# A change to a kernel

A Trainium2 kernel in raw Bass. Each change is traced through the code before it is run; then its result is given, and at the end why.

## The inputs

From the reference program:

~~~python
D_MODEL = 1024
BATCH = 1
SEQ = 512
DEPTH = 2
DEC_BATCH = 8
DEC_SEQ = 8
PAST_LEN = 4096
PAGE_SIZE = 128
H_RET = 4
DK_RET = D_MODEL // 8
DV_RET = D_MODEL // 4
D_RET_QK = H_RET * DK_RET
D_RET_V = H_RET * DV_RET
RET_CHUNK = 128
ROPE_BASE = 10000.0
D_LRU = D_MODEL
N_LRU_BLOCKS = 8
LRU_BLOCK = D_LRU // N_LRU_BLOCKS
CONV_W = 4
RG_C = 8.0
D_FF = 4 * D_MODEL
NORM_EPS = 1e-6
GN_EPS = 1e-5
D_IN = 2 * D_RET_QK + 2 * D_RET_V + 2 * D_LRU + 2 * D_MODEL
kernel_name = 'hybrid_retention_rglru_adaln_step'
_drawn_inputs = setup_inputs
def setup_inputs(seed: int = 0) -> dict:
    key = jax.random.key(seed)
    ks = jax.random.split(key, 32)
    f32 = jnp.float32
    def nrm(k, shape, scale):
        return jax.random.normal(k, shape, f32) * scale
    u = jax.random.uniform(ks[20], (DEPTH, D_LRU), f32, 0.9, 0.999)
    a0 = u ** (1.0 / RG_C)
    lru_lambda = jnp.log(a0) - jnp.log1p(-a0)
    return {
        'x_prompt': nrm(ks[0], (BATCH, SEQ, D_MODEL), 1.0),
        'x_sample': nrm(ks[1], (DEC_BATCH, DEC_SEQ, D_MODEL), 1.0),
        'c_prompt': nrm(ks[2], (BATCH, D_MODEL), 1.0),
        'c_sample': nrm(ks[3], (DEC_BATCH, D_MODEL), 1.0),
        'state_ret': nrm(ks[4], (DEPTH, DEC_BATCH, H_RET, DK_RET, DV_RET), 0.5),
        'state_lru': nrm(ks[5], (DEPTH, DEC_BATCH, D_LRU), 0.5),
        'state_conv': nrm(ks[6], (DEPTH, DEC_BATCH, CONV_W - 1, D_LRU), 1.0),
        'w_ada': nrm(ks[7], (DEPTH, D_MODEL, 6 * D_MODEL), 0.5 * D_MODEL ** -0.5),
        'b_ada': nrm(ks[8], (DEPTH, 6 * D_MODEL), 0.01),
        'norm1_g': 1.0 + nrm(ks[9], (DEPTH, D_MODEL), 0.02),
        'norm2_g': 1.0 + nrm(ks[10], (DEPTH, D_MODEL), 0.02),
        'w_in': nrm(ks[11], (DEPTH, D_MODEL, D_IN), D_MODEL ** -0.5),
        'w_proj_ret': nrm(ks[12], (DEPTH, D_RET_V, D_MODEL), D_RET_V ** -0.5),
        'w_proj_lru': nrm(ks[13], (DEPTH, D_LRU, D_MODEL), D_LRU ** -0.5),
        'w_out': nrm(ks[14], (DEPTH, D_MODEL, D_MODEL), D_MODEL ** -0.5),
        'conv_w': nrm(ks[15], (DEPTH, CONV_W, D_LRU), CONV_W ** -0.5),
        'conv_b': nrm(ks[16], (DEPTH, D_LRU), 0.01),
        'w_rg_a': nrm(ks[17], (DEPTH, N_LRU_BLOCKS, LRU_BLOCK, LRU_BLOCK), LRU_BLOCK ** -0.5),
        'b_rg_a': nrm(ks[18], (DEPTH, D_LRU), 0.01),
        'w_rg_x': nrm(ks[19], (DEPTH, N_LRU_BLOCKS, LRU_BLOCK, LRU_BLOCK), LRU_BLOCK ** -0.5),
        'b_rg_x': nrm(ks[21], (DEPTH, D_LRU), 0.01),
        'lru_lambda': lru_lambda,
        'w_mlp1': nrm(ks[22], (DEPTH, D_MODEL, D_FF), D_MODEL ** -0.5),
        'w_mlp2': nrm(ks[23], (DEPTH, D_FF, D_MODEL), D_FF ** -0.5),
        'final_g': 1.0 + nrm(ks[24], (D_MODEL,), 0.02),
    }
def setup_inputs(seed=0):
    import zlib
    import numpy as np
    out = dict(_drawn_inputs(seed))
    spreads = {}
    factors = {'norm2_g': 4.523, 'b_rg_a': 38.392, 'b_rg_x': 8.0, 'final_g': 8.224}
    for name, (base, spread) in spreads.items():
        noise = np.random.default_rng([zlib.crc32(name.encode()), seed]).standard_normal(out[name].shape)
        drawn = base * np.exp(spread * noise) if base else spread * noise
        out[name] = __import__('jax').numpy.asarray(drawn.astype(out[name].dtype))
    for name, factor in factors.items():
        out[name] = (out[name] * factor).astype(out[name].dtype)
    return out
~~~

## The kernel

This version passes the check below. Parts that the changes do not touch are left out, as marked.

~~~python
from contextlib import ExitStack
import numpy as np
import concourse.bass as bass
from concourse import mybir
F32 = mybir.dt.float32
F32R = mybir.dt.float32r
ALU = mybir.AluOpType
ACT = mybir.ActivationFunctionType
DM, SEQ, DEPTH, DB, DS, PAST = 1024, 512, 2, 8, 8, 4096
HEADS, DK, DV, CHUNK = 4, 128, 256, 128
GELU_CUBE = 0.044715
NORM_EPS, GN_EPS, DEC_W = 1e-6, 1e-5, 4
KT = DM // 128
COLS = 32
HALVES = 64
HALF_P, HALF_S = SEQ // 2, DB * DS // 2
HALF = HALF_P + HALF_S
TOK = 2 * HALF
GROUPS = 1 + DB
ADA_COLS = 6 * DM
ADA_GROUPS = ADA_COLS // 512
ADA_PROLOGUE = 4
# ... lines 23 to 35 left out
AT_MA, AT_G, AT_XL, AT_GL, _, AT_MB, AT_LRU, AT_OUT = (16 + 8 * n for n in range(8))
# ... lines 37 to 52 left out
        self.eng, self.sem, self.base, self.n = eng, sem, base, 0
# ... lines 54 to 65 left out
def build(nc, stream, ada_in, x_in, c_in, small_in, fg_in, h0_in, conv_in, wrg_in, state_in, const_in,
          y_out, ret_p_out, lru_out, conv_out, ret_s_out):
    ctx = ExitStack()
    with ctx:
# ... lines 70 to 84 left out
        h_hi = place("h_hi", [128, KT, TOK], F32R)
# ... lines 86 to 91 left out
        tmp = place("tmp", [128, 8, TOK])
        side = place("side", [128, 2, 672])
        v_tok = place("v_tok", [128, SEQ // 128, DM], F32, offs["tmp"])
# ... lines 95 to 100 left out
        first_raw = [ada_raw] + [[place(f"first_raw{g}_{q}", [128, 1024], F32, offs[home] + q * 4096) for q in range(4)]
                                 for g, home in ((1, "b_hi"), (2, "b_lo"), (3, "h_lo"), (4, "h_hi"))]
        x_part = place("x_part", [128, 2, NB_S], F32, offs["side"] + 4096)
        on_p = place("on_p", [128, 2, DV], F32, offs["tmp"] + 4 * 4096)
# ... lines 105 to 112 left out
        wrg = place("wrg", [128, 2, 256])
        taps = place("taps", [128, STRIP])
        o_lo = place("o_lo", [128, KT, TOK], F32R, offs["tmp"])
# ... lines 116 to 122 left out
        fg = place("fg", [128, KT])
        lru_c = place("lru_c", [128, DEPTH * KT, GROUPS])
        conv_c = place("conv_c", [128, DEPTH * KT, GROUPS, 3])
        ada = place("ada", [128, 6 * KT, GROUPS])
# ... lines 127 to 155 left out
        def sem(name):
            return ctx.enter_context(nc.semaphore(name))
# ... lines 158 to 160 left out
        params_loaded, setup_act, setup_dve = sem("params_loaded"), sem("setup_act"), sem("setup_dve")
# ... lines 162 to 165 left out
        first_loaded = [ada_loaded] + [[sem(f"first_loaded{g}_{n}") for n in range(4)] for g in range(1, ADA_PROLOGUE + 1)]
# ... lines 167 to 170 left out
        rstd_ready, xn_ready, h_rounded, h_ready = sem("rstd_ready"), sem("xn_ready"), sem("h_rounded"), sem("h_ready")
# ... lines 172 to 179 left out
        s_mv_ready, s_gstd_ready, s_chain, s_on_ready = sem("s_mv_ready"), sem("s_gstd_ready"), sem("s_chain"), sem("s_on_ready")
        s_turned, s_o_t_ready = sem("s_turned"), sem("s_o_t_ready")
        g_sig, g_gated, g_rounded, o_split = sem("g_sig"), sem("g_gated"), sem("g_rounded"), sem("o_split")
        ret_mixed = sem("ret_mixed")
        conv_chain, conv_kept = sem("conv_chain"), sem("conv_kept")
        wrg_loaded = [sem(f"wrg_loaded{n}") for n in range(2)]
        gates_ready, gates_read, r_ready, a_ready, e_ready, e_root = sem("gates_ready"), sem("gates_read"), sem("r_ready"), sem("a_ready"), sem("e_ready"), sem("e_root")
        lru_chain, cube_ready, gelu_tanh, gelu_ready = (
            sem("lru_chain"), sem("cube_ready"), sem("gelu_tanh"), sem("gelu_ready"))
        lru_u_ready, scans_done, y_ready, y_rounded = sem("lru_u_ready"), sem("scans_done"), sem("y_ready"), sem("y_rounded")
        mb_sig, m_ready, m_rounded, m_split = sem("mb_sig"), sem("m_ready"), sem("m_rounded"), sem("m_split")
        gate_chain, x_mixed, x_mlp = sem("gate_chain"), sem("x_mixed"), sem("x_mlp")
        u_ready, u_rounded, u_split = sem("u_ready"), sem("u_rounded"), sem("u_split")
        half_done, x_last, last_chain = sem("half_done"), sem("x_last"), sem("last_chain")
        y_done, y_rest, stored, waited = sem("y_done"), sem("y_rest"), sem("stored"), sem("waited")
        scaled, s_scaled, spread, spread_kept = sem("scaled"), sem("s_scaled"), sem("spread"), sem("spread_kept")
        c_cleared, strip_ready, hist_ready = sem("c_cleared"), sem("strip_ready"), sem("hist_ready")
        def carry(eng):
            eng.sem_inc(waited, 1)
        start_at_1 = {
            "dve": (x_mlp, x_mixed, qk_ready, conv_kept, lru_u_ready, scans_done, y_ready, gelu_ready, s_ready),
            "act": (o_t_ready, s_o_t_ready, gates_read, state_stored[0], state_stored[1], ret_p_stored),
            "pe": (o_ready, s_o_ready),
            "pool": (o_split,),
        }
        std, rstd = qk[:, 0, 0:HALF], qk[:, 0, HALF:TOK]
# ... lines 206 to 208 left out
        def tmp_s(n):
            return samples(tmp) if n % 2 else h_s[:].rearrange("p k (a c) -> p k a c", a=2)
        def by_sample(tile):
            return samples(tile).rearrange("p k a (b t) -> p k a b t", t=DS)
        def to_samples(rows):
            return rows[:, :, 1:GROUPS].rearrange("p k (a b) -> p k a b", a=2).unsqueeze(4).to_broadcast([128, KT, 2, DB // 2, DS])
        def half_cols(h):
            return slice(h * HALF, (h + 1) * HALF)
        def last_std(h):
            return qk[:, 2, 2 * h * PART:(2 * h + 1) * PART]
        def last_rstd(h):
            return qk[:, 2, (2 * h + 1) * PART:(2 * h + 2) * PART]
        def strips_of_half(tile):
            return tile.rearrange("p (q c) -> p q c", q=STRIPS)
        def column(tile, m):
            return tile[:, m:m + 1, 0:1].rearrange("p o a -> p (o a)")
        def halves(row):
            return row.rearrange("p (a b) -> p a b", a=2)
        def lru_rows(m):
            return [lru_t[:, q, :] for q in (m % 2, 2 + m % 2, 4 + m % 2, 6, 7)]
        block = ctx.enter_context(nc.Block())
        @block.sync
        def _(sp):
            def load(t, slot):
                sp.dma_start(raw[:, slot, :], stream[bass.ds(t, 1)].rearrange("o p n -> (o p) n")).then_inc(raw_loaded[slot], 16)
            def load_range(lay, first, count):
                with sp.Fori(0, count // 4) as i:
                    for j in range(4):
                        sp.wait_ge(l_split, lay * LAYER_TILES + i * 4 + (first + j + 1))
                        load(lay * LAYER_TILES + i * 4 + (first + j + 4), j)
            def load_ada(n, before):
                for j in range(4):
                    sp.wait_ge(ada_used, before * 4 + j + 1)
                    sp.dma_start(ada_raw[j][:], ada_in[n * 4 + j]).then_inc(ada_loaded[j], 16)
            def load_into(n, slots, loaded):
                for j in range(4):
                    sp.dma_start(slots[j][:], ada_in[n * 4 + j]).then_inc(loaded[j], 16)
            def load_step(lay, t):
                sp.wait_ge(l_split, lay * LAYER_TILES + (t + 1))
                if t >= AT_V:
                    sp.wait_ge(tile_done, lay * LAYER_TILES + (t + 1))
                load(lay * LAYER_TILES + (t + 4), t % 4)
            for n in range(ADA_PROLOGUE):
                load_into(n, first_raw[n], first_loaded[n])
# ... lines 253 to 258 stand in the diff
                        load_step(lay, t)
                        if t % 2 == 1 and t < 9:
                            n = ADA_PROLOGUE + t // 2
                            load_ada(n, n - 1)
                else:
                    load_range(lay, 0, AT_V)
                    for t in range(AT_V, AT_MA):
                        load_step(lay, t)
                load_range(lay, AT_MA, AT_OUT + 4 - AT_MA)
                n = ADA_JOINT[2 * lay + 1]
                sp.wait_ge(m_split, lay * KT + KT)
                load_ada(n, n - 1 - 3 * lay)
                load_into(n + 1, two_raw, two_loaded)
                load_into(n + 2, first_raw[1], first_loaded[1])
                load_into(n + 3, first_raw[2], first_loaded[2])
                load_range(lay, AT_OUT + 4, 4)
                if lay == 0:
                    for qt in range(QUARTERS):
                        for t in range(16):
                            sp.wait_ge(l_split, qt * 16 + (AT_MLP + t + 1))
# ... lines 279 to 282 left out
                            if qt == QUARTERS - 1 and t == 10:
                                load_into(ADA_JOINT[2] + 2, first_raw[4], first_loaded[4])
                                load_into(ADA_JOINT[2] + 3, first_raw[3], first_loaded[3])
# ... lines 286 to 289 left out
            for h, m in ((0, 0), (0, 2), (0, 4), (1, 2), (1, 6)):
                if h or m < 4:
                    sp.wait_ge(y_done, 3 + m + 2 if h else min(m + 2, 3))
                if not h and m:
                    sp.wait_ge(y_rest, m - 1)
                sp.dma_start(y_out[:, h, m:m + 2, :], y_half[:, h, m:m + 2, :]).then_inc(stored, 16)
        @block.scalar
        def _(act):
# ... lines 298 to 300 left out
            act.dma_start(tmp[:, 0, 0:KT * GROUPS], c_in).then_inc(c_loaded, 16)
            act.dma_start(small[:], small_in).then_inc(small_loaded, 16)
            act.dma_start(const[:, 0:NFIRST], const_in[:, 0:NFIRST]).then_inc(const_loaded, 16)
            act.dma_start(x[:], x_in).then_inc(x_loaded, 16)
            for t in range(2):
                act.dma_start(raw[:, t, :], stream[t]).then_inc(raw_loaded[t], 16)
            act.wait_ge(c_loaded, 16)
            c_raw, c_sig, c_silu = (tmp[:, n, 0:KT * GROUPS] for n in range(3))
            A(c_sig, c_raw, ACT.Sigmoid).then_inc(setup_act, 1)
            act.wait_ge(small_loaded, 16)
            lam = small[:, :, S_LAM:S_LAM + KT]
            e_abs, e_neg = tmp[:, 3, 0:16].rearrange("p (l k) -> p l k", l=2), tmp[:, 4, 0:16]
# ... lines 313 to 322 stand in the diff
                A(weight_h[:, j % 2, :], raw[:, (j + 2) % 4, :], ACT.Copy).then_inc(h_split, 1)
            def copied(lay, off, i, j):
                act.wait_ge(acc_free, lay * LAYER_TILES + i * 4 + (off + j + 3))
            def ada_row_out(p):
                act.wait_ge(ada_used, p * 8 + 8)
                A(ada_row[:], misc[:, 2 + p % 2, :], ACT.Copy).then_inc(ada_copied, 1)
            def ada_sum_out(p):
                act.wait_ge(ada_turned, p + 1)
                act.wait_ge(ada_ready, p + 2)
                pair = misc[:, 2 + p % 2, 0:384].rearrange("p (q c) -> p q c", q=4)[:, :, 0:2 * PAIR].rearrange("p q (g c) -> p g q c", g=2)
                A(ada_sum[:].rearrange("p (g q) c -> p g q c", g=2), pair[:, :, :, 0:GROUPS], ACT.Copy).then_inc(ada_out_ready, 1)
            def square_last(n):
                act.wait_ge(squares_ready, n + 1)
                A(qk[:, 1, :], x[:, KT - 1, :], ACT.Square).then_inc(act_squares, 1)
            def norm_std(n):
                act.wait_ge(mean_ready, n + 1)
                A(std, misc[:, 0, 0:HALF], ACT.Sqrt, bias=eps_n[:]).then_inc(std_ready, 1)
            def scale_tile(m, scale):
                A(prompt(one(tmp, m)), prompt(one(x, m)), ACT.Identity, scale=column(scale, m)).then_inc(scaled, 1)
            def load_root_table():
                A(gstd[:, 0:1], eps_n[:], ACT.Sqrt)
            def high(n, shift_at):
# ... lines 345 to 352 stand in the diff
                square_last(n)
                scale_tile(KT - 1, scale)
                norm_std(n)
                ada_row_out(group // 2)
                ada_sum_out(group // 2)
                act.wait_ge(ada_ready, NORM_SHIFT[n] + 2)
                if n == 2:
                    act.wait_ge(ada_used, (group + 3) * 4)
                high(n, shift_at)
                ada_row_out(group // 2 + 1)
            for lay in range(DEPTH):
                if lay == 0:
# ... lines 365 to 379 stand in the diff
                else:
                    joint(2, scale1, 0)
                def ada_between(t):
                    if lay == 1 and t == 2:
                        ada_sum_out(ADA_JOINT[2] // 2 + 1)
                    if lay == 0 and 2 <= t < 10:
                        p = (ADA_PROLOGUE + (t - 2) // 2) // 2
                        if t % 4 == 0:
                            ada_row_out(p)
                        elif t % 4 == 1:
                            ada_sum_out(p)
# ... lines 391 to 400 left out
                def o_evac(i, c, n):
                    act.wait_ge(on_turned, n + 1)
                    dst = o_t[:, bass.ds(i * 4, 4), (c // 2) * HALF + (c % 2) * CHUNK:(c // 2) * HALF + (c % 2) * CHUNK + CHUNK]
                    A(dst, misc[:, 3, :].rearrange("p (c d) -> p c d", c=4), ACT.Copy).then_inc(o_t_ready, 1)
# ... lines 405 to 429 left out
                def round_gated(m):
                    act.wait_ge(g_gated, lay * 8 + m + 1)
                    A(one(b_hi, m), one(tmp, m), ACT.Copy).then_inc(g_rounded, 1)
                for i in range(2):
                    for j in range(4):
# ... lines 435 to 443 left out
                        A(one(tmp, zero + m), acc[j % 2][:, :, 0:HALF], ACT.Sigmoid).then_inc(g_sig, 1)
# ... lines 445 to 474 left out
                def gate_tanh(m):
# ... lines 476 to 481 left out
                    act.dma_start(wrg[:, slot, :], wrg_in[lm + 2]).then_inc(wrg_loaded[slot], 16)
# ... lines 483 to 516 left out
                with act.Fori(0, 2) as i:
                    for j in range(4):
# ... lines 519 to 521 left out
                        A(one(tmp, m), acc[j % 2][:, :, 0:HALF], ACT.Sigmoid).then_inc(mb_sig, 1)
                        A(one(b_hi, m), one(qk, m), ACT.Copy).then_inc(y_rounded, 1)
                for m in range(KT):
                    split_h(lay, AT_LRU, 0, m)
                    act.wait_ge(m_ready, lay * 8 + m + 1)
                    A(one(h_hi, m), one(mix, m), ACT.Copy).then_inc(m_rounded, 1)
                act.wait_ge(scales_ready, 2 * lay + 2)
                for m in range(KT):
# ... lines 530 to 533 left out
                    if m == 5:
                        load_root_table()
                act.wait_ge(x_mixed, lay * 8 + KT + 1)
                joint(2 * lay + 1, scale2, 3 * KT)
                def ada_in_mlp(qt, t):
                    if qt == 0 and t == 2:
                        ada_sum_out(ADA_JOINT[2 * lay + 1] // 2 + 1)
                    if lay == 0 and qt % 2 and t == 3:
                        ada_row_out((ADA_MLP + qt) // 2)
                    if lay == 0 and qt % 2 and t == 4:
                        ada_sum_out((ADA_MLP + qt) // 2)
                if lay == DEPTH - 1:
                    act.wait_ge(y_ready, DEPTH * 8 + 1)
                    act.wait_ge(conv_kept, DEPTH * 8 + 1)
                    act.dma_start(lru_out, lru_c[:]).then_inc(stored, 16)
                    act.dma_start(conv_out, conv_c[:]).then_inc(stored, 16)
                for qt in range(QUARTERS):
                    for m in range(8):
# ... lines 552 to 554 left out
                        A(one(b_hi, m), tmp[:, 2 + m % 2, :].rearrange("p (a b) -> p a b", a=2), ACT.Copy).then_inc(u_rounded, 1)
                    if qt == QUARTERS - 1 and lay == 0:
                        act.wait_ge(scales_ready, 2 * lay + 3)
                    for m in range(8):
# ... lines 559 to 561 left out
                        if qt == QUARTERS - 1 and m:
# ... lines 563 to 565 left out
                            else:
                                A(tmp[:, m - 1, :], x[:, m - 1, :], ACT.Identity, scale=fg[:, m - 1:m]).then_inc(scaled, 1)
                            if m == 5:
                                load_root_table()
# ... lines 570 to 572 left out
                act.wait_ge(x_last, h + 1)
                act.wait_ge(squares_ready, 2 * DEPTH + 1)
                A(qk[:, 1, half_cols(h)], x[:, KT - 1, half_cols(h)], ACT.Square).then_inc(act_squares, 1)
            def last_scale(h):
                A(tmp[:, KT - 1, half_cols(h)], x[:, KT - 1, half_cols(h)], ACT.Identity, scale=fg[:, KT - 1:KT]).then_inc(scaled, 1)
            def last_root(h):
                act.wait_ge(mean_ready, 2 * DEPTH + h + 1)
                A(last_std(h), acc[0][:, h, 0:PART], ACT.Sqrt, bias=eps_q[:], scale=0.25).then_inc(std_ready, 1)
            def keep_spread():
                act.wait_ge(spread, 2 * DEPTH + 1)
                A(strips_of_half(qk[:, 3, 0:HALF]), misc[:, :, 0:PART], ACT.Copy).then_inc(spread_kept, 1)
# ... lines 584 to 593 stand in the diff
            act.wait_ge(stored, 16 * (2 + KT))
            for j in range(2):
                act.wait_ge(wrg_loaded[j], 16 * (DEPTH * KT // 2 + 1))
            for j in range(4):
                act.wait_ge(raw_loaded[j], 16 * (STREAM // 4))
        @block.vector
        def _(dve):
            V = nc.vector
            dve.sem_inc(acc_free, 2)
            for one_more in start_at_1["dve"]:
                dve.sem_inc(one_more, 1)
# ... lines 605 to 607 left out
            V.memset(c_act[:], 0.0).then_inc(c_cleared, 1)
            dve.wait_ge(setup_act, 1)
            dve.wait_ge(c_cleared, 1)
            c_raw, c_sig = (tmp[:, n, 0:KT * GROUPS].rearrange("p (k c) -> p k c", k=KT) for n in range(2))
# ... lines 612 to 616 left out
            e, d, s, s2, p, rl = (tmp[:, 4, 16 * n:16 * n + 16] for n in range(6))
            ch = Chain(dve, setup_dve, 1)
            ch.link(V.tensor_scalar(d, e, 2.0, None, ALU.add))
# ... lines 620 to 623 left out
            for k in (13, 11, 9, 7, 5, 3):
                ch.link(V.scalar_tensor_tensor(p, p, 1.0 / k, s2, ALU.add, ALU.mult))
            ch.link(V.scalar_tensor_tensor(p, p, 1.0, s, ALU.add, ALU.mult))
            ch.link(V.tensor_scalar(rl.rearrange("p (l k) -> p l k", l=2), lam, -1.0, 0.0, ALU.mult, ALU.max))
            ch.link(V.scalar_tensor_tensor(s, p, 2.0, rl, ALU.mult, ALU.add))
# ... lines 629 to 636 left out
            def first_split(t):
                dve.wait_ge(raw_loaded[t], 16)
                V.tensor_copy(weight_h[:, t, :], raw[:, t, :]).then_inc(h_split, 1)
                dve.wait_ge(h_split, t + 1)
                V.tensor_tensor(weight_l[:, t, :], raw[:, t, :], weight_h[:, t, :].bitcast(F32), ALU.subtract).then_inc(l_split, 1)
            def split_l(lay, off, i, j):
                dve.wait_ge(h_split, lay * LAYER_TILES + i * 4 + (off + j + 3))
                V.tensor_tensor(weight_l[:, j % 2, :], raw[:, (j + 2) % 4, :], weight_h[:, j % 2, :].bitcast(F32), ALU.subtract).then_inc(l_split, 1)
            def done(lay, off, i, j):
                dve.wait_ge(tile_done, lay * LAYER_TILES + i * 4 + (off + j + 1))
            def copied(lay, off, i, j):
                dve.wait_ge(acc_free, lay * LAYER_TILES + i * 4 + (off + j + 3))
            def root(n):
                dve.wait_ge(std_ready, n + 1)
                V.reciprocal(rstd, std).then_inc(rstd_ready, 1)
# ... lines 652 to 671 stand in the diff
                for m in range(KT):
                    dve.wait_ge(scaled, n * KT + m + 1)
                    V.tensor_tensor(prompt(one(tmp, m)), prompt(one(tmp, m)), spread_p, ALU.mult).then_inc(xn_ready, 1)
                    if m == (0 if n else KT - 1):
                        dve.wait_ge(s_scaled, 2 * n + 2)
                        dve.wait_ge(ada_ready, NORM_SHIFT[n] + 2)
                        shift_samples(n, shift_at)
                if n % 2 == 0:
                    dve.wait_ge(ada_used, (ADA_JOINT[n] if n else 0) * 4 + 16)
                low(n, shift_at)
            for lay in range(DEPTH):
                dve.wait_ge(x_mlp, lay * 32 + 1)
                carry(dve)
                def gains(lay, scale, seg, g_at):
                    gb = small[:, bass.ds(lay, 1), g_at:g_at + KT].rearrange("p o k -> p (o k)").unsqueeze(2).to_broadcast([128, KT, GROUPS])
# ... lines 687 to 692 stand in the diff
                    norm(0, scale1, 0)
                    dve.wait_ge(tables_loaded, 16)
                    dve.wait_ge(params_loaded, 16 * 3)
                else:
                    norm(2, scale1, 0)
                for off, factor in ((AT_Q, 1.0), (AT_K, DK ** -0.5)):
                    for j in range(4):
                        done(lay, off, 0, j)
                        a = acc[j % 2][:, :, 0:HALF]
                        c0 = 4 * (j % 2)
                        t1, t2 = (o_t[:, c0 + q, :].rearrange("p (a b) -> p a b", a=2) for q in range(2))
# ... lines 704 to 709 left out
                        V.tensor_tensor(qk[:, off - AT_Q + j, :], o_t[:, c0, :], o_t[:, c0 + 1, :], ALU.add).then_inc(qk_ready, 1)
                for j in range(8):
                    if j % 4 == 3:
# ... lines 713 to 717 left out
                        V.tensor_tensor(v_half, misc[0:NB_S, half, :], v_half, ALU.add).then_inc(v_ready, 1)
                    split_l(lay, AT_V, 0, j)
                for i in range(2):
                    for c in range(4):
# ... lines 722 to 735 left out
                        for e in range(2 if c else 0):
                            last = V.scalar_tensor_tensor(s_p[:, e, :], s_p[:, e, :], cdec[:, bass.ds(i * 2 + e, 1)], misc[:, 2, e * 256:e * 256 + 256], ALU.mult, ALU.add)
# ... lines 738 to 748 left out
                def split_gated(m):
                    dve.wait_ge(g_rounded, lay * 8 + m + 1)
                    V.tensor_tensor(one(o_lo, m), one(tmp, m), one(b_hi, m).bitcast(F32), ALU.subtract).then_inc(o_split, 1)
                for i in range(2):
                    for j in range(4):
# ... lines 754 to 771 left out
                        V.tensor_tensor(one(tmp, m), acc[j % 2][:, :, 0:HALF], one(tmp, m), ALU.mult).then_inc(acc_free, 1)
# ... lines 773 to 778 left out
                        for half in range(2):
                            pair = 2 * half + j % 2
                            s = s_s[:, e, 2 * pair:2 * pair + 2, :].rearrange("p b n -> p (b n)")
                            V.scalar_tensor_tensor(s, s, cdec_s[:, bass.ds(h, 1)], misc[:, 2 + half, :], ALU.mult, ALU.add).then_inc(s_state_ready, 1)
# ... lines 783 to 789 left out
                for m in range(KT):
# ... lines 791 to 793 left out
                    kept = conv_c[:, n, 1:GROUPS, :]
# ... lines 795 to 804 left out
                    for k in range(1, DEC_W - 1):
                        ch.link(V.scalar_tensor_tensor(taps[:, 0:TAPS], strip[:, k:k + TAPS], w(k), taps[:, 0:TAPS], ALU.mult, ALU.add))
                    by_group = lambda v: v[:, PAD + SEQ:STRIP].rearrange("p (a b t) -> p a b t", a=2, t=PAD + DS)
                    V.scalar_tensor_tensor(prompt(one(qk, m)), halves(strip[:, PAD:PAD + SEQ]), w(PAD), halves(taps[:, 0:SEQ]), ALU.mult, ALU.add)
                    V.scalar_tensor_tensor(sample(one(qk, m)).rearrange("p a (b t) -> p a b t", t=DS), by_group(strip)[:, :, :, PAD:PAD + DS], w(PAD),
                                           by_group(taps)[:, :, :, 0:DS], ALU.mult, ALU.add)
                    V.tensor_copy(conv_c[:, n, 0, :], strip[:, SEQ:SEQ + PAD])
# ... lines 812 to 814 left out
                def gated_input(m):
# ... lines 816 to 818 left out
                    V.tensor_scalar(t0, t0, 0.5, 0.5, ALU.mult, ALU.add).then_inc(r_ready, 1)
                    V.scalar_tensor_tensor(halves(t1), halves(t1), 1.0, one(qk, m), ALU.add, ALU.mult)
                def root_argument(m):
# ... lines 822 to 825 left out
                    V.scalar_tensor_tensor(t0, t0, 1.0, t2, ALU.add, ALU.mult).then_inc(e_ready, 1)
                def scans(m):
# ... lines 828 to 836 left out
                    ch.link(V.tensor_tensor(hz, first(a), lru_c[:, n, 1:GROUPS].rearrange("p (a b) -> p a b", a=2), ALU.mult))
                    V.memset(first(a), 0.0)
                    ch.link(V.tensor_tensor(first(u), first(u), hz, ALU.add))
                    ch.link(V.tensor_tensor_scan(h[:, 0, 0:HALF_P], a[:, 0, 0:HALF_P], u[:, 0, 0:HALF_P], 0.0, ALU.mult, ALU.add))
                    V.tensor_tensor_scan(h[:, 1, 0:HALF_P], a[:, 1, 0:HALF_P], u[:, 1, 0:HALF_P], h[:, 0, HALF_P - 1:HALF_P], ALU.mult, ALU.add)
                    for q in range(2):
                        last = V.tensor_tensor_scan(h[:, q, HALF_P:HALF], a[:, q, HALF_P:HALF], u[:, q, HALF_P:HALF], 0.0, ALU.mult, ALU.add)
                    ch.link(last)
                    V.tensor_copy(lru_c[:, n, 0:1], h[:, 1, HALF_P - 1:HALF_P])
                    V.tensor_copy(lru_c[:, n, 1:GROUPS].rearrange("p (a b) -> p a b", a=2),
                                  sample(h).rearrange("p a (b t) -> p a b t", t=DS)[:, :, :, DS - 1]).then_inc(scans_done, 1)
                def gelu_inner(m):
                    dve.wait_ge(acc_free, lay * LAYER_TILES + (AT_GL + 2 * m + 3))
                    V.scalar_tensor_tensor(side[:, m % 2, 0:TOK], side[:, m % 2, 0:TOK], 1.0 / GELU_CUBE, lru_rows(m)[0], ALU.add, ALU.mult).then_inc(cube_ready, 1)
                def gelu(m):
                    dve.wait_ge(gelu_tanh, lay * 8 + (m + 1))
                    g = lru_rows(m)[0]
                    V.scalar_tensor_tensor(g, side[:, m % 2, 0:TOK], 1.0, g, ALU.add, ALU.mult).then_inc(gelu_ready, 1)
# ... lines 855 to 880 left out
                def merge(m):
                    done(lay, AT_LRU, 0, m)
                    V.tensor_tensor(one(tmp, m), acc[m % 2][:, :, 0:HALF], one(tmp, m), ALU.mult).then_inc(acc_free, 1)
                    copied(lay, AT_LRU, 0, m)
                    V.tensor_tensor(one(mix, m), one(mix, m), one(tmp, m), ALU.add).then_inc(m_ready, 1)
                def split_merged(m):
                    dve.wait_ge(m_rounded, lay * 8 + m + 1)
                    V.tensor_tensor(one(h_lo, m), one(mix, m), one(h_hi, m).bitcast(F32), ALU.subtract).then_inc(m_split, 1)
# ... lines 889 to 894 left out
                def gated_add(j, m, gate_at, base, signal, left):
                    dve.wait_ge(signal, left + 1)
                    a = acc[j % 2][:, :, 0:HALF]
                    gate = ada[:, bass.ds(m + gate_at, 1), 0:1].rearrange("p o q -> p (o q)")
                    gs = ada[:, bass.ds(m + gate_at, 1), 1:GROUPS].rearrange("p o (a b) -> p (o a) b", a=2).unsqueeze(3).to_broadcast([128, 2, 4, DS])
                    V.scalar_tensor_tensor(prompt(one(x, m)), prompt(a), gate, prompt(one(x, m)), ALU.mult, ALU.add)
# ... lines 901 to 904 left out
                    V.tensor_tensor(xs, xs, ts.rearrange("p (a b) -> p a b", a=2), ALU.add).then_inc(signal, 1)
# ... lines 906 to 915 left out
                for qt in range(QUARTERS):
                    with dve.Fori(0, 2) as i:
                        for j in range(4):
                            n, m = lay * 32 + qt * 8 + i * 4 + j, i * 4 + j
                            done(lay, AT_MLP, qt * 4 + i, j)
                            V.tensor_scalar(tmp[:, j % 2, :].rearrange("p (a b) -> p a b", a=2), acc[j % 2][:, :, 0:HALF], 0.0, None, ALU.max).then_inc(acc_free, 1)
                            split_l(lay, AT_MLP, qt * 4 + i, j)
                            dve.wait_ge(u_rounded, n + 1)
                            V.tensor_tensor(one(b_lo, m), tmp[:, 2 + j % 2, :].rearrange("p (a b) -> p a b", a=2), one(b_hi, m).bitcast(F32), ALU.subtract).then_inc(u_split, 1)
# ... lines 925 to 934 left out
            def last_add(h):
# ... lines 936 to 942 left out
                a, gs = acc[1][:, h, 0:HALF], ada[:, 5 * KT + m, 1 + h * DB // 2:1 + (h + 1) * DB // 2].unsqueeze(2).to_broadcast([128, DB // 2, DS])
                ts = x_part[:, 0, h * HALF_S:(h + 1) * HALF_S]
                V.scalar_tensor_tensor(x[:, m, at:at + HALF_P], a[:, 0:HALF_P], ada[:, 5 * KT + m, 0:1], x[:, m, at:at + HALF_P], ALU.mult, ALU.add)
# ... lines 946 to 948 left out
                V.tensor_tensor(xs, xs, ts, ALU.add).then_inc(x_last, 1)
# ... lines 950 to 952 left out
            def last_product(h, m):
# ... lines 954 to 958 left out
                V.tensor_tensor(strips_of_half(y_half[:, h, m, :]), strips_of_half(tmp[:, m, half_cols(h)]), misc[:, :, h * PART:(h + 1) * PART], ALU.mult).then_inc(y_done, 1)
# ... lines 960 to 968 left out
        def _(pool):
            G = nc.gpsimd
            def sum_squares(wait, chain, between=None):
                for m in range(KT - 1):
# ... lines 973 to 980 left out
                    G.tensor_tensor(qk[:, 0, :], qk[:, 0, :], qk[:, 1, :], ALU.add).then_inc(square_chain, 1)
                    pool.wait_ge(square_chain, chain + m * 2 + 1)
                pool.sem_inc(squares_ready, 1)
            def add_bias(p):
# ... lines 985 to 987 left out
                G.tensor_tensor(ada[:, seg * KT:(seg + 1) * KT, :], ada_sum[:], bias, ALU.add).then_inc(ada_ready, 1)
# ... lines 989 to 992 left out
            for lay in range(DEPTH):
# ... lines 994 to 1012 left out
                def stage_samples(h):
# ... lines 1014 to 1016 left out
                    dst = q_sm[:].rearrange("p (a b s) -> p a b s", a=2, s=COLS)[:, :, :, 0:DS]
                    src = sample(one(qk, h)).rearrange("p a (b t) -> p a b t", t=DS)
                    for a in range(2):
                        dec = qdec[:, bass.ds(h, 1), CHUNK:CHUNK + DS].to_broadcast([128, 4, DS])
                        last = G.tensor_tensor(dst[:, a], src[:, a], dec, ALU.mult)
                    last.then_inc(s_stage_ready, 1)
                def gate_head(h):
                    pool.wait_ge(s_o_t_ready, lay * 4 + h + 1 + 1)
                    for m in (2 * h, 2 * h + 1):
                        pool.wait_ge(acc_free, lay * LAYER_TILES + (AT_G + m + 3))
                        G.tensor_tensor(one(tmp, m), one(tmp, m), one(o_t, m), ALU.mult).then_inc(g_gated, 1)
# ... lines 1028 to 1036 left out
                for qt in range(QUARTERS):
                    for j in range(8):
                        pool.wait_ge(acc_free, lay * LAYER_TILES + qt * 16 + (AT_MLP + j + 3))
                        G.tensor_tensor(tmp[:, 2 + j % 2, :], tmp[:, j % 2, :], tmp[:, j % 2, :], ALU.mult).then_inc(u_ready, 1)
# ... lines 1041 to 1050 left out
            for m in range(3, KT):
                G.tensor_tensor(y_half[:, 0, m, :], tmp[:, m, half_cols(0)], qk[:, 3, half_cols(0)], ALU.mult).then_inc(y_rest, 1)
        @block.tensor
        def _(pe):
# ... lines 1055 to 1085 left out
            def spread_root(n):
                pe.wait_ge(rstd_ready, n + 1)
                for h in range(2):
                    rows, _ = strips_of(h)
                    last = M(misc[:, h, 0:HALF], pick[rows, :], rstd[rows, :], start=True, stop=True)
                last.then_inc(spread, 1)
            def first_mean():
                pe.wait_ge(squares_ready, 1)
                pe.wait_ge(act_squares, KT // 2)
                for m in range(KT):
                    for h in range(2):
                        rows, cols = strips_of(h)
                        last = M(misc[rows, 0, 0:HALF], mean_w[:, 0:HALVES], qk[:, m, cols], start=(m == 0), stop=(m == KT - 1))
                last.then_inc(mean_ready, 1)
            def first_pair(lay, off, n):
                pe.wait_ge(l_split, lay * LAYER_TILES + off + 2)
                pe.wait_ge(acc_free, lay * LAYER_TILES + off + 2)
                def on_high(j, first):
                    for k in range(first, first + KT // 2):
                        if j == 0:
                            pe.wait_ge(h_rounded, n * 9 + k + 2)
                        for w in (weight_h, weight_l):
                            for half in range(2):
                                M(acc[j][:, half, 0:HALF], w[:, j, k * 128:(k + 1) * 128], h_hi[:, k, half * HALF:(half + 1) * HALF], start=(k == 0 and w is weight_h), stop=False)
                def on_low(j):
                    for k in range(KT):
                        if j == 0:
                            pe.wait_ge(h_ready, n * 9 + k + 2)
                        for half in range(2):
                            last = M(acc[j][:, half, 0:HALF], weight_h[:, j, k * 128:(k + 1) * 128], h_lo[:, k, half * HALF:(half + 1) * HALF], start=False, stop=(k == KT - 1))
                    last.then_inc(tile_done, 1)
                on_high(0, 0)
                on_high(0, KT // 2)
                on_high(1, 0)
                on_low(0)
# ... lines 1121 to 1123 left out
            for lay in range(DEPTH):
                def ada_group(n, loads, slots=ada_raw, loaded=ada_loaded, between=None):
                    p, odd = n // 2, n % 2
                    pe.wait_ge(ada_ready, p + 1)
                    at_col = 0 if odd else PAIR
                    for j in range(4):
                        pe.wait_ge(loaded[j], loads * 16 + 16)
                        for kk in range(2):
                            k = 2 * j + kk
                            cols = slice(COLS * (k % 4), COLS * (k % 4 + 1))
                            last = M(misc[cols, 2 + p % 2, :], c_act[:, k, at_col:at_col + COLS], slots[j][:, kk * 512:(kk + 1) * 512],
                                     start=(odd == 0 and k < 4), stop=(odd == 1 and k >= 4))
                        last.then_inc(ada_used, 1)
                        if j == 1 and between is not None:
                            between()
# ... lines 1139 to 1144 left out
                def joint(which):
                    n, before = ADA_JOINT[which], {1: 5, 2: 10, 3: 11}[which]
                    def spread_and_turn():
                        spread_root(which)
                        turn(n // 2)
                    ada_group(n, before)
                    mean_square(which)
                    ada_group(n + 1, which - 1, two_raw, two_loaded)
                    third, fourth = (1, 2) if which % 2 else (4, 3)
                    loads = which // 2 + 1 if which % 2 else 0
                    ada_group(n + 2, loads, first_raw[third], first_loaded[third], spread_and_turn)
# ... lines 1156 to 1166 stand in the diff
                    joint(2)
                def ada_between(t):
                    if lay == 1 and t == 2:
                        turn(ADA_JOINT[2] // 2 + 1)
                    if lay == 0 and 2 <= t < 10:
                        n = ADA_PROLOGUE + (t - 2) // 2
                        if t % 2 == 0:
                            ada_group(n, n - ADA_PROLOGUE + 1)
                        elif t % 4 == 1:
                            turn(n // 2)
                first_pair(lay, AT_Q, 2 * lay)
                for t in range(2, AT_V):
                    stream_tile(lay, AT_Q, 0, t, h_hi, h_lo)
                    ada_between(t)
                def v_chunk(j, c):
# ... lines 1182 to 1185 left out
                    for kk in range(2):
                        k = 2 * (j % 4) + kk
                        wh, wl = (w[:, j % 2, kk * 512:(kk + 1) * 512] for w in (weight_h, weight_l))
                        t_hi, t_lo = (one(t, k).rearrange("p a b -> p (a b)")[:, cols] for t in (h_hi, h_lo))
# ... lines 1190 to 1218 left out
                for i in range(2):
                    for c in range(4):
# ... lines 1221 to 1227 left out
                        stream_tile(lay, AT_MA, lay * 0, 4 * i + c, h_hi, h_lo)
# ... lines 1229 to 1263 left out
                for i in range(2):
                    for j in range(4):
# ... lines 1266 to 1270 left out
                        stream_tile(lay, AT_G, i, j, h_hi, h_lo)
# ... lines 1272 to 1288 left out
                plain(lay, AT_XL, h_hi, h_lo)
                def gates(m):
                    n = lay * 8 + m
                    pe.wait_ge(conv_kept, n + 1 + 1)
                    pe.wait_ge(wrg_loaded[m % 2], lay * 64 + 16 * (m // 2 + 1))
                    pe.wait_ge(gates_read, n + 1)
                    for gate in range(2):
                        for half in range(2):
                            last = M(misc[:, 2 * gate + half, 0:HALF], wrg[:, m % 2, gate * 128:(gate + 1) * 128], qk[:, m, half * HALF:(half + 1) * HALF],
# ... lines 1298 to 1301 left out
                for m in range(KT):
                    gates(m)
                    stream_tile(lay, AT_GL, 0, 2 * m, h_hi, h_lo)
                    stream_tile(lay, AT_GL, 0, 2 * m + 1, b_hi, o_lo, None if m else b_parts(o_split, lay * 8 + 1))
                plain(lay, AT_MB, h_hi, h_lo)
                plain(lay, AT_LRU, b_hi, b_lo, b_parts(acc_free, lay * LAYER_TILES + (AT_MB + 2)))
                plain(lay, AT_OUT, h_hi, h_lo, b_parts(m_split, lay * 8))
                joint(2 * lay + 1)
                def ada_in_mlp(qt, t):
                    if qt == 0 and t == 2:
                        turn(ADA_JOINT[2 * lay + 1] // 2 + 1)
                    if lay == 0 and t == 3:
                        ada_group(ADA_MLP + qt, qt + 6)
                    if lay == 0 and qt % 2 and t == 4:
                        turn((ADA_MLP + qt) // 2)
                for qt in range(QUARTERS):
                    if qt == 0:
                        first_pair(lay, AT_MLP, 2 * lay + 1)
                    for m in range(0 if qt else 2, 8):
                        stream_tile(lay, AT_MLP, qt * 4, m, h_hi, h_lo)
# ... lines 1322 to 1402 left out
def kernel(**inputs):
# ... lines 1404 to 1425 left out
    arrays = {
# ... lines 1427 to 1431 left out
        "fg_in": np.ascontiguousarray(a["final_g"].reshape(KT, 128).T),
        "h0_in": behind_prompt(a["state_lru"].reshape(DEPTH, DB, KT, 128).transpose(3, 0, 2, 1).reshape(128, DEPTH * KT, DB)),
        "conv_in": behind_prompt(a["state_conv"].reshape(DEPTH, DB, 3, KT, 128).transpose(4, 0, 3, 1, 2).reshape(128, DEPTH * KT, DB, 3)),
        "wrg_in": np.concatenate([w_rg, w_rg[:2]]),
# ... lines 1436 to 1454 left out
~~~

## The check

Each version is built for the chip and then run in the instruction-level simulator with its race detector on. The run must end, and the outputs must be finite and agree with the reference within bounds. A version can fail by a data race, a semaphore race, a deadlock, NaN or inf, wrong values, a read of memory that it has not written, or a refusal by the build. The simulator fills memory that was never written with NaN and refuses most reads of bytes that still belong to an earlier tile.

## Change 1, to the kernel above

~~~diff
--- before.py
+++ after.py
@@ -253,6 +253,10 @@
             for t in (2, 3):
                 load(t, t)
             sp.dma_start(const[:, NFIRST:NCONST], const_in[:, NFIRST:NCONST]).then_inc(tables_loaded, 16)
+            for dst, src in [(fg[:], fg_in), (lru_c[:], h0_in), (conv_c[:], conv_in)]:
+                sp.dma_start(dst, src).then_inc(params_loaded, 16)
+            for t in range(2):
+                sp.dma_start(wrg[:, t, :], wrg_in[t]).then_inc(wrg_loaded[t], 16)
             for lay in range(DEPTH):
                 if lay == 0:
                     for t in range(AT_MA):
@@ -313,10 +317,6 @@
             A(e_abs, lam, ACT.Abs).then_inc(setup_act, 1)
             act.wait_ge(setup_act, 2)
             A(e_neg, tmp[:, 3, 0:16], ACT.Exp, scale=-1.0).then_inc(setup_act, 1)
-            for dst, src in [(fg[:], fg_in), (lru_c[:], h0_in), (conv_c[:], conv_in)]:
-                act.dma_start(dst, src).then_inc(params_loaded, 16)
-            for t in range(2):
-                act.dma_start(wrg[:, t, :], wrg_in[t]).then_inc(wrg_loaded[t], 16)
             def split_h(lay, off, i, j):
                 act.wait_ge(tile_done, lay * LAYER_TILES + i * 4 + (off + j + 1))
                 act.wait_ge(raw_loaded[(j + 2) % 4], lay * (LAYER_TILES * 4) + i * 16 + 16 * (off // 4 + (j + 2) // 4 + 1))
@@ -345,8 +345,8 @@
                 for m in range(KT):
                     act.wait_ge(xn_ready, n * 9 + (m + 2 if n and m else m + 1))
                     A(prompt(one(h_hi, m)), prompt(one(tmp, m)), ACT.Identity, bias=column(ada, m + shift_at)).then_inc(h_rounded, 1)
-                    if m == 0:
-                        act.wait_ge(xn_ready, n * 9 + (2 if n else 9))
+                    if m == 0 and n:
+                        act.wait_ge(xn_ready, n * 9 + 2)
                         A(samples(h_hi), tmp_s(n), ACT.Copy).then_inc(h_rounded, 1)
             def joint(n, scale, shift_at):
                 group = ADA_JOINT[n]
@@ -365,15 +365,16 @@
                     act.wait_ge(x_loaded, 16)
                     for m in range(0, KT, 2):
                         A(qk[:, m, :], x[:, m, :], ACT.Square).then_inc(act_squares, 1)
+                    act.wait_ge(c_cleared, 1)
+                    load_root_table()
+                    norm_std(0)
                     ada_row_out(0)
-                    load_root_table()
                     ada_sum_out(0)
                     act.wait_ge(scales_ready, 1)
                     for m in range(KT):
-                        if m == 4:
-                            norm_std(0)
+                        if m == 6:
+                            ada_row_out(1)
                         scale_tile(m, scale1)
-                    ada_row_out(1)
                     ada_sum_out(1)
                     act.wait_ge(ada_ready, 2 + 2)
                     high(0, 0)
@@ -584,10 +585,10 @@
             last_square(0)
             last_scale(0)
             last_root(0)
+            keep_spread()
             last_square(1)
-            keep_spread()
+            last_root(1)
             last_scale(1)
-            last_root(1)
             for h, m, ready, count in ((1, 0, y_done, 5), (0, 6, y_rest, 5), (1, 4, y_done, 9)):
                 act.wait_ge(ready, count)
                 act.dma_start(y_out[:, h, m:m + 2, :], y_half[:, h, m:m + 2, :]).then_inc(stored, 16)
@@ -652,20 +653,23 @@
             def scale_samples(n, source, scale):
                 V.tensor_tensor(by_sample(tmp), by_sample(source), to_samples(scale), ALU.mult).then_inc(s_scaled, 1)
             def shift_samples(n, shift_at):
+                if n == 0:
+                    V.tensor_tensor(by_sample(h_hi), by_sample(tmp), to_samples(ada[:, shift_at:shift_at + KT, :]), ALU.add).then_inc(h_rounded, 1)
                 dst = tmp_s(n).rearrange("p k a (b t) -> p k a b t", t=DS)
                 V.tensor_tensor(dst, by_sample(tmp), to_samples(ada[:, shift_at:shift_at + KT, :]), ALU.add).then_inc(xn_ready, 1)
             def low(n, shift_at):
+                if n == 0:
+                    dve.wait_ge(xn_ready, 9)
                 dve.wait_ge(h_rounded, n * 9 + 2)
                 V.tensor_tensor(samples(h_lo), tmp_s(n), samples(h_hi).bitcast(F32), ALU.subtract).then_inc(h_ready, 1)
                 for m in range(KT):
-                    dve.wait_ge(h_rounded, n * 9 + (m + 2 if m else 1))
+                    dve.wait_ge(h_rounded, n * 9 + m + 2)
                     V.scalar_tensor_tensor(prompt(one(h_lo, m)), prompt(one(tmp, m)), column(ada, m + shift_at), prompt(one(h_hi, m)).bitcast(F32),
                                            ALU.add, ALU.subtract).then_inc(h_ready, 1)
             def norm(n, scale, shift_at):
                 scale_samples(n, x, scale)
-                if n == 0:
-                    first_split(1)
-                root(n)
+                if n:
+                    root(n)
                 dve.wait_ge(s_scaled, 2 * n + 1)
                 dve.wait_ge(spread, n + 1)
                 V.tensor_tensor(samples(tmp), samples(tmp), spread_s.unsqueeze(1).to_broadcast([128, KT, 2, HALF_S]), ALU.mult).then_inc(s_scaled, 1)
@@ -687,6 +691,8 @@
                     V.scalar_tensor_tensor(scale[:], ada[:, seg * KT:(seg + 1) * KT, :], 1.0, gb, ALU.add, ALU.mult).then_inc(scales_ready, 1)
                 if lay == 0:
                     first_split(0)
+                    first_split(1)
+                    root(0)
                     dve.wait_ge(ada_ready, 1 + 2)
                     gains(lay, scale1, 1, S_G1)
                     dve.wait_ge(scales_ready, 1)
@@ -1156,11 +1162,10 @@
                     ada_group(n + 3, max(loads, 1), first_raw[fourth], first_loaded[fourth])
                 if lay == 0:
                     ada_group(0, 0, first_raw[0], first_loaded[0])
-                    ada_group(1, 0, first_raw[1], first_loaded[1])
+                    ada_group(1, 0, first_raw[1], first_loaded[1], first_mean)
                     turn(0)
-                    first_mean()
+                    spread_root(0)
                     ada_group(2, 0, first_raw[2], first_loaded[2])
-                    spread_root(0)
                     ada_group(3, 0, first_raw[3], first_loaded[3])
                     turn(1)
                 else:
~~~

### Trace

1. The hunks in order.
 (a) `sync`: three `params_loaded` DMAs and the two first `wrg` DMAs move from ACT to SP.
 (b) `scalar`: those same lines are removed.
 (c) `high`: the sample copy into `h_hi`, with its `h_rounded` increment, now runs only for n > 0.
 (d) ACT prologue: `c_cleared` wait, root table and `norm_std(0)` come before `ada_row_out(0)`; `ada_row_out(1)` comes at m == 6.
 (e) ACT tail: `keep_spread()` and `last_root(1)` come earlier.
 (f) DVE: `shift_samples` writes `h_hi` samples for n == 0 and increments `h_rounded`; `low` waits change; `first_split(1)` and `root(0)` move.
 (g) the DVE prologue receives those two.
 (h) PE: `first_mean` becomes the `between` of group 1; `spread_root(0)` precedes group 2.

2. Hunks (a) and (b). The targets `fg`, `lru_c`, `conv_c` and `wrg` are printed with their own `place` lines and no shared offset. `params_loaded` still reaches 48 before DVE's `wait_ge(params_loaded, 16 * 3)`. `wrg_loaded[t]` gets its first 16 from SP; the later ACT load of slot m%2 raises the same semaphore. The gates wait `lay * 64 + 16 * (m // 2 + 1)` asks 16 for m = 0, and the refill should follow the reading of the slot; those lines (482 to 516) are partly left out, but they are not altered. Only the issuing queue differs. The increments stay at 16, and the Trainium skill's DMA page takes the full 16 as landing. Closed.

3. Hunk (d), eps and table. Does `load_root_table` read `eps_n` before it is written? The new `act.wait_ge(c_cleared, 1)` orders ACT after DVE's `V.memset(c_act[:], 0.0).then_inc(c_cleared, 1)`. The lines just before it (605 to 607) are left out, so where `eps_n` is set is not seen; the added wait fits that purpose.

4. Hunks (d), (g), (h): is there a cycle? PE runs group 0, then group 1 with `first_mean` after j == 1. `first_mean` waits for `squares_ready` 1 and `act_squares` 4; ACT issues four squares, m = 0, 2, 4, 6, before anything else here. `mean_ready` 1 releases `norm_std(0)`, which sets `std_ready` 1. DVE's `root(0)` then sets `rstd_ready` 1. PE finishes j = 2, 3, so `ada_used` is 8; ACT's `ada_row_out(0)` proceeds, and `turn(0)` follows. `spread_root(0)` has its root. Group 2 needs `ada_ready` 2, group 3 the same, p = 1. ACT scales m = 0..5, then waits `ada_used` 16, which groups 2 and 3 supply without needing `scaled`. No cycle appears.

5. PSUM in (h). Group 1 accumulates in `misc[cols, 2 + 0, :]`, bank 2, while `first_mean` writes `misc[rows, 0, 0:HALF]`, bank 0. The Trainium skill's PSUM page limits what `first_mm` clears to the 2 KiB bank, so the open group in bank 2 keeps its bits. ACT reads bank 0 after `mean_ready`; `spread_root` writes it after `rstd_ready`, which follows `std_ready`. Ordered.

6. `first_split(1)` now follows `first_split(0)`: `h_split` goes 1, 2 and `l_split` 1, 2, as the waits `t + 1` ask. `norm_std(0)` overwrites `qk[:, 0, 0:HALF]` only after the last mean matmul, and the odd squares are read by then as well. Closed.

7. Hunk (e). `keep_spread` waits for `spread` 2*DEPTH+1 = 5, the first after four joint spreads. It needs `last_root(0)`, already issued. If PE formed the second mean before the first half's spread, ACT would block ahead of `last_square(1)`. Those PE lines (1322 to 1402) are left out, so nothing is claimed.

8. Hunks (c) and (f): what does `h_rounded` count at n = 0? Before, ACT made all nine increments in one order: prompt 0 gives 1, samples give 2, prompt 1 gives 3. A count of k+2 therefore meant samples and prompts 0..k. Now eight come from ACT's prompt tiles and one from DVE's `V.tensor_tensor(by_sample(h_hi), ...).then_inc(h_rounded, 1)`.

9. Is DVE's increment ordered before ACT's second? ACT's m = 0 waits `xn_ready` ≥ 1, m = 1 waits ≥ 2, up to m = 7 waits ≥ 8. DVE raises those eight in its m loop; after m = 7's product it waits `s_scaled` 2 and `ada_ready`, and then calls `shift_samples`. So ACT's condition holds before the sample instruction. ACT also waits `ada_ready` 4 before `high(0, 0)`, an increment from Pool; DVE waits on `ada_ready` too, yet that is a common release and not an edge between them. The former `act.wait_ge(xn_ready, 9)` was the only printed edge, and it is now under `n`.

10. PE in `first_pair`, n = 0, j = 0: k = 0 waits `h_rounded` ≥ 2, k = 3 waits ≥ 5, k = 6 waits ≥ 8. The value 2 is met by ACT 0 and DVE, or by ACT 0 and ACT 1. In the second case the matmul reads `h_hi[:, 0, 0:288]`, whose last 32 columns are samples that DVE has not finished. Only k = 7, needing 9, forces DVE in. No other wait in `first_pair` before k = 0 names DVE's sample write: `l_split` 2 comes from the early splits and `acc_free` 2 from DVE's start. Lines 1121 to 1123 sit after the matmuls.

11. Does likely timing hide it? After `ada_ready` 4, DVE's sample op covers 512 elements, and ACT needs two prompt tiles of 512 columns. DVE would usually finish before ACT's second tile, so values may come out right; the order still rests on speed alone.

12. DVE's own waits: `low` waits `xn_ready` 9, raised after its `h_hi` write, so its `h_rounded` ≥ m+2 means ACT's m+1 tiles. For DVE this closes; for PE it does not.

13. Forecast: the prologue reordering holds together, but `h_rounded` takes unordered increments from two engines, and PE's waits from 2 to 8 can be met by different sets. The semaphore race is expected first; the underlying unordered read of the `h_hi` samples is its data-race face and ranks next. The hidden tail order is a smaller doubt.

Verdict before the run: it fails with a semaphore race (chance of passing: 8 in 100).

### Result

The version failed with a semaphore race.

~~~text
SemaphoreRace: PE (I-7217) waits for semaphore $154 h_rounded >= 2, which can be met by DVE (I-2933) (incremented it to 1), Activation (I-753) (incremented it to 2) and also by Activation (I-753) (incremented it to 2), Activation (I-755) (incremented it to 3), Activation (I-757) (incremented it to 4), Activation (I-759) (incremented it to 5), Activation (I-761) (incremented it to 6), Activation (I-763) (incremented it to 7), Activation (I-765) (incremented it to 8), Activation (I-767) (incremented it to 9): on hardware the wait may pass after either.
~~~

## Trying a fix

Steps 9 and 10 found it: PE's `h_rounded` >= 2 is met by DVE I-2933 with Activation I-753, or by I-753 with I-755. ACT needs DVE's increment before its second; waiting for `h_rounded` 2 after m = 0 supplies that for every PE wait.

~~~diff
--- before.py
+++ after.py
@@ -346,4 +346,6 @@
                     act.wait_ge(xn_ready, n * 9 + (m + 2 if n and m else m + 1))
                     A(prompt(one(h_hi, m)), prompt(one(tmp, m)), ACT.Identity, bias=column(ada, m + shift_at)).then_inc(h_rounded, 1)
+                    if m == 0 and n == 0:
+                        act.wait_ge(h_rounded, 2)
                     if m == 0 and n:
                         act.wait_ge(xn_ready, n * 9 + 2)
~~~

Only ACT's m = 0 and DVE's sample write can make the first two counts, and the other seven follow both, so 2 to 9 each name one set. DVE needs no `h_rounded` before its sample write, and all its `scaled` counts come before `high(0, 0)`, so no cycle appears. The sample rounding stays on DVE. The remaining risk is the reordered tail, where `keep_spread()` now precedes `last_square(1)` and PE's lines are not printed. Chance of passing: 83 in 100.

The patched version passed the check.

The pass confirms that the extra edge removes the race and exposes no second fault in the simulator; the patched version was not run on a chip. The patch cures the fault but orders more than the `h_hi` reads need: ACT's prompt tiles 1 to 7 now follow DVE's sample write. That gives up their overlap, which dropping the `xn_ready` 9 wait had allowed. DVE keeps the sample rounding. No other printed place needs mending. The reordered tail passed only as part of the whole.

## Why change 1 failed

A wait for at least a count stands only for the increments it is meant to cover if no other set can reach that count first; the message applies this rule. Before the change these lines were protected twice: ACT made all nine increments of norm 0 in program order, and its wait for `xn_ready` 9 held its second prompt tile behind DVE's sample result.

A chip could be harmed: a matmul at k = 0 streams 288 columns including 32 samples, and the Trainium skill says engines synchronise only through semaphores. In the simulated run DVE came first; the bad order was not run.

The trace in hindsight. The forecast was right, and steps 8 to 10 decided it. Step 7 is false in "the first after four joint spreads". Of the four earlier `spread` increments, one is the prologue's `spread_root(0)` and three come from `joint(1)`, `joint(2)` and `joint(3)`; the wait for 5 itself is right. Step 11's expectation that DVE usually comes first agrees with the run's order. Steps 2, 3 and 7 rested on left-out lines; the patched version leaves those places as the change made them and passed, which settles the doubts about `eps_n` and the tail for the simulator.

To carry over. When one of several increments of a counting semaphore moves to another engine, list for every intermediate wait value which sets of increments can reach it, and look for the edge that the removed wait used to give.
